# A change to a kernel

A Trainium2 kernel in raw Bass. Each change is traced through the code before it is run; then its result is given, and at the end why.

## The inputs

From the reference program:

~~~python
D_MODEL = 1024
BATCH = 1
SEQ = 256
DEPTH = 2
DEC_BATCH = 8
DEC_SEQ = 4
PAST_LEN = 2048
PAGE_SIZE = 128
GLA_HEADS = 4
GLA_DK = D_MODEL // 2
GLA_DV = D_MODEL
GLA_HDK = GLA_DK // GLA_HEADS
GLA_HDV = GLA_DV // GLA_HEADS
GLA_GATE_RANK = 16
GLA_TAU = 16.0
GLA_CHUNK = 64
GLA_SPLITS = [GLA_DK, 2 * GLA_DK, 2 * GLA_DK + GLA_DV, 2 * GLA_DK + 2 * GLA_DV]
GLA_IN = 2 * GLA_DK + 2 * GLA_DV + GLA_GATE_RANK
D_RNN = 1280
RG_BLOCKS = 8
RG_BLOCK = D_RNN // RG_BLOCKS
CONV_W = 4
RG_C = 8.0
PEER_HEADS = 8
PEER_NKEYS = 128
PEER_N = PEER_NKEYS * PEER_NKEYS
PEER_DQ = 256
PEER_DHALF = PEER_DQ // 2
PEER_TOPK = 16
PEER_TOKEN_BLOCK = 256
EPS = 1e-6
N_GLA = (DEPTH + 1) // 2
N_RG = DEPTH // 2
kernel_name = 'hybrid_gla_rglru_peer_step'
~~~

The reference program's inputs, by name, type and shape:

~~~text
x_prompt: float32 [1, 256, 1024]
x_sample: float32 [8, 4, 1024]
c_prompt: float32 [1, 1024]
c_sample: float32 [8, 1024]
state_gla: float32 [1, 8, 4, 128, 256]
state_rglru_h: float32 [1, 8, 1280]
state_rglru_conv: float32 [1, 8, 3, 1280]
ada_w: float32 [2, 1024, 6144]
ada_b: float32 [2, 6144]
norm_mix_g: float32 [2, 1024]
norm_ffn_g: float32 [2, 1024]
gla_w_in: float32 [1, 1024, 3088]
gla_w_gate2: float32 [1, 16, 512]
gla_b_gate: float32 [1, 512]
gla_onorm_g: float32 [1, 256]
gla_w_out: float32 [1, 1024, 1024]
rg_w_in: float32 [1, 1024, 2560]
rg_conv_w: float32 [1, 4, 1280]
rg_conv_b: float32 [1, 1280]
rg_w_a: float32 [1, 8, 160, 160]
rg_b_a: float32 [1, 1280]
rg_w_x: float32 [1, 8, 160, 160]
rg_b_x: float32 [1, 1280]
rg_lambda: float32 [1, 1280]
rg_w_out: float32 [1, 1280, 1024]
peer_w_q: float32 [2, 1024, 2048]
peer_sub_keys: float32 [2, 8, 2, 128, 128]
peer_u: float32 [2, 16384, 1024]
peer_v: float32 [2, 16384, 1024]
final_norm_g: float32 [1024]
~~~

## The kernel

This version passes the check below. Parts that the changes do not touch are left out, as marked.

~~~python
from contextlib import ExitStack
import concourse.bass as bass
from concourse import mybir
F32 = mybir.dt.float32
F32R = mybir.dt.float32r
U32 = mybir.dt.uint32
BF16 = mybir.dt.bfloat16
ALU = mybir.AluOpType
ACT = mybir.ActivationFunctionType
AX_X = mybir.AxisListType.X
P = 128
D = 1024
KD = D // P
SEQ = 256
NB, NT = 8, 4
T = SEQ + NB * NT
NSEQ = 1 + NB
EPS = 1e-6
HEADS, HDV = 4, 256
CH = 64
NCH = SEQ // CH
# ... lines 22 to 27 left out
GROUPS = SEQ // 2
LATE = GROUPS // 2
# ... lines 30 to 81 left out
MIX_ROW = {7: (2, 0), 9: (2, 1), 13: (3, 0), 15: (3, 1), 18: (4, 0), 19: (4, 1)}
# ... lines 83 to 107 left out
def build_step(nc, xt, ct, par, con, ada, gla_in, w_lr, w_gate2, gla_out, wq, keys, u_tab, u_rows, v_tab, rg_in, gates,
               rg_out, rg_tail, gla_state, h_state, conv_state,
               y_out, gla_p_out, gla_s_out, h_out, conv_p_out, conv_s_out):
    with ExitStack() as ctx:
        def sb(name, shape, dt=F32):
            return ctx.enter_context(nc.sbuf_tensor(name, shape, dt))
        def sem(name):
            return ctx.enter_context(nc.semaphore(name))
        hid_hi = sb("hid_hi", [P, KD, T], F32R)
        hid_lo = sb("hid_lo", [P, KD, T], F32R)
        raw = sb("raw", [P, RING, D])
        w_hi = sb("w_hi", [P, 2, D], F32R)
        w_lo = sb("w_lo", [P, 2, D], F32R)
# ... lines 121 to 124 left out
        mod = sb("mod", [P, 2, 6, KD, NSEQ])
        parm = sb("parm", [P, PAR_N])
        const = sb("const", [P, 2 * P])
        cond = sb("cond", [P, KD, NSEQ])
        coef = sb("coef", [P, KD, NSEQ])
# ... lines 130 to 133 left out
        def area(at, *dims, dt=F32, parts=P):
            n = 1
            for d in dims:
                n *= d
            v = arena[0:parts, at:at + n]
            if dt != F32:
                v = v.bitcast(dt)
            if len(dims) == 2:
                return v.rearrange("p (a b) -> p a b", a=dims[0])
            if len(dims) == 3:
                return v.rearrange("p (a b c) -> p a b c", a=dims[0], b=dims[1])
            return v
        acts = area(0, NKEY, SEQ)
        h_rep, mix_acc = area(32768, D), area(32768, D)
        picked = [area(33792 + D * b, D) for b in range(GRING)]
        v_rows = v_tab.rearrange("l i j d -> (l i j) d")
        x2 = area(0, KD, T)
# ... lines 151 to 176 left out
        q_own = area(6912, NB, P + NT)[:, :, 0:P].rearrange("p b (h t) -> p b h t", h=HEADS)[:, :, :, 0:NT]
# ... lines 178 to 187 left out
        mult = xb
# ... lines 189 to 193 left out
        tmp_s = area(20320, RT, NB, NT)
        hl_out = area(20640, RT, NSEQ)
# ... lines 196 to 203 left out
        pa_f = area(18816, SLOTS)
        pb_f = area(18944, SLOTS)
        pa = area(19072, SLOTS, dt=U32)
        pb = area(19200, SLOTS, dt=U32)
        slot = area(19328, 3, SLOTS)
        ssum = area(19712, 2, PH)
        scor = [area(19776, 16, NKEY), area(21824, 16, NKEY), area(23872, 4, NKEY)]
        cand = area(24384, PH, 256)
        val = area(26432, 16, TOPK)
        idx = area(26688, 16, TOPK, dt=U32)
        best = area(26944, PH, TOPK)
        slot_s = area(27072, 3, PICKS)
        pick_id, pick_w = sel_i[:, 0, SEQ:T].bitcast(U32), sel_i[:, 1, SEQ:T]
# ... lines 217 to 224 stand in the diff
        def ccol(name, parts=P):
            lo, hi = CON_COLS[name]
            return const[0:parts, lo:hi] if hi <= 2 * P else const_gla[0:parts, lo - 2 * P:hi - 2 * P]
        ident, iota = ccol("ident"), ccol("iota")
        pu = ctx.enter_context(nc.psum_tensor("pu", [P, 4, 512], F32))
        pm = ctx.enter_context(nc.psum_tensor("pm", [P, 4, 512], F32))
        raw_full = [sem(f"raw_full{s}") for s in range(RING)]
        hi_done = sem("hi_done")
        lo_done = sem("lo_done")
        split_used = sem("split_used")
        raw_used = sem("raw_used")
        gate_used = sem("gate_used")
        pu_evac = sem("pu_evac")
        x_ready = sem("x_ready")
        y_done = sem("y_done")
        inv_ready = sem("inv_ready")
        coef_ready = sem("coef_ready")
        smp_own = sem("smp_own")
        smp_ready = sem("smp_ready")
        smp_low = sem("smp_low")
        u_gelu = sem("u_gelu")
        u_prod = sem("u_prod")
        x_out = sem("x_out")
        x_back = sem("x_back")
# ... lines 249 to 254 stand in the diff
        hrep_done = sem("hrep_done")
        dot_ready = sem("dot_ready")
        dot_done = sem("dot_done")
        sgelu_ready = sem("sgelu_ready")
        swa_ready = sem("swa_ready")
        scaled_ready = sem("scaled_ready")
        mix_added = sem("mix_added")
        vec = sem("vec")
        act_own = sem("act_own")
        (consts_in, ones_set, cond_ready, side_in, sq_ready, sum_ready, mean_ready, root_ready, hid_ready, hh_ready,
         hl_ready) = [sem(n) for n in (
            "consts_in", "ones_set", "cond_ready", "side_in", "sq_ready", "sum_ready", "mean_ready", "root_ready",
            "hid_ready", "hh_ready", "hl_ready")]
        (lr_ready, lrt_ready, z_ready, absz_ready, minz_ready, log_ready, cum_ready, exps_ready, dend_ready,
         edend_ready, ke_ready, q_ready, qk_ready, tr_ready, tr_evac, sc_ready, sc_masked, qm_zero, qm_ready,
         kem_ready, os_ready, os_evac, o_ready, o_evac, ds_ready, s_new, st_in, st_used, stn_ready, st_out,
         omean_ready, oroot_ready, oinv_ready, osc_ready, otr_ready, og_ready, og_low, gla_p_done) = [sem(n) for n in (
# ... lines 272 to 276 left out
        (rg_side, conv_ready, tanh_ready, exp_a_ready, sqrt_ready, sp_ready, gelu_y, lame_ready, hs_ready, hg_ready) = [
            sem(n) for n in ("rg_side", "conv_ready", "tanh_ready", "exp_a_ready", "sqrt_ready", "sp_ready", "gelu_y",
                             "lame_ready", "hs_ready", "hg_ready")]
        (key_in, s_ready, s_evac, shift_ready, exp_ready, slot_ready, slot_t, sel_ready, oh_ready, oh_used,
         eq_ready, ob_act, ob_vec, abs_done, w_made, wh_ready, w_ready, lo_pool, ada_row_ready, ada_tr, mod_ready,
         out_ready, outs_done) = [sem(n) for n in (
# ... lines 283 to 288 left out
        TR = [("v0", 0, 2), ("v0", 1, 3), ("v0", 2, 0), ("v0", 3, 1), ("ke", 0, 2), ("kes", 0, 3), ("ke", 1, 0), ("ke", 2, 1),
# ... lines 290 to 292 left out
        O_BANK = [3, 2, 3, 2]
# ... lines 294 to 321 left out
        def _(sp_):
            for n, name in enumerate(order):
# ... lines 324 to 334 left out
                if name[:2] == "wq":
                    sp_.wait_ge(x_ready, KD + 2 * KD * int(name[2]))
# ... lines 337 to 345 left out
                elif name[:2] == "uv":
# ... lines 347 to 374 left out
                    sp_.dma_start(x2, x_keep).then_inc(x_back, 16)
# ... lines 376 to 386 left out
        def _(pool):
            def norm_samples(n, lay, j_shift):
# ... lines 389 to 400 left out
                pool.tensor_tensor(h_s, h_s, shift_s, ALU.add).then_inc(smp_ready, 1)
# ... lines 402 to 464 left out
            pool.memset(area(6912, NB * (P + NT)), 0.0).then_inc(qm_zero, 1)
# ... lines 466 to 505 left out
        def _(act):
            own = [0]
            def link(ins):
                own[0] += 1
                ins.then_inc(act_own, 1)
                act.wait_ge(act_own, own[0])
# ... lines 512 to 520 left out
            def ada_half(g, half, acc):
                if half == 0:
                    act.wait_ge(raw_used, KD * (g + 1))
                if g or half:
                    act.wait_ge(ada_tr, 2 * g + half)
                act.activation(ada_row[:], acc[:, half * P:half * P + P], ACT.Copy).then_inc(ada_row_ready, 1)
# ... lines 527 to 543 left out
            def high(s4, s2, full):
                act.wait_ge(raw_full[s4], full)
                act.activation(w_hi[:, s2, :], raw[:, s4, :], ACT.Copy).then_inc(hi_done, 1)
            def project(name, dest):
                total, m0, n0 = counts[name], SPLIT[name], STREAM[name]
                def group(i, first):
                    for s in range(2 if first else 0, 4):
                        act.wait_ge(split_used, i * 4 + (m0 + s - 1))
                        if not (first and s < 2):
                            act.activation(dest[:, i * 4 + (s - 2), :], pu[:, (s - 2) % 4, 0:T], ACT.Copy).then_inc(pu_evac, 1)
# ... lines 554 to 558 left out
                for s in range(2):
                    act.wait_ge(split_used, m0 + total - 1 + s)
                    act.activation(dest[:, total - 2 + s, :], pu[:, 2 + s, 0:T], ACT.Copy).then_inc(pu_evac, 1)
# ... lines 562 to 575 left out
            def square(n, kk):
                if n:
                    act.wait_ge(x_ready, (n - 1) * KD + kk + 1)
                act.activation(hid[:, kk, :], x[:, kk, :], ACT.Square).then_inc(sq_ready, 1)
            def norm_high(n, lay, j_shift):
                for kk in range(KD):
                    if kk == 2:
                        act.wait_ge(smp_ready, n + 1)
                        act.activation(hid_hi[:, :, SEQ:T], hid[:, :, SEQ:T], ACT.Copy).then_inc(hh_ready, 1)
                    act.wait_ge(hid_ready, n * KD + kk + 1)
                    if n == 0:
                        act.activation(hid_hi[:, kk, 0:SEQ], hid[:, kk, 0:SEQ], ACT.Copy).then_inc(hh_ready, 1)
                    else:
                        act.activation(hid_hi[:, kk, 0:SEQ], hid[:, kk, 0:SEQ], ACT.Identity,
                                       bias=mod[:, lay, j_shift, kk, 0:1]).then_inc(hh_ready, 1)
# ... lines 591 to 605 left out
            def peer(lay):
# ... lines 607 to 612 left out
                for n in range(9):
                    act.wait_ge(s_ready, lay * 9 + n + 1)
                    act.activation(scor[n // 4][:, 4 * (n % 4):4 * (n % 4) + 4, :],
                                   pm[:, n % 4, :].rearrange("p (a n) -> p a n", a=4), ACT.Copy).then_inc(s_evac, 1)
                act.wait_ge(hrep_ready, lay + 1)
                for half in range(2):
                    last = act.activation(h_rep[:, half * 512:half * 512 + 512], pm[:, 1 + half, :], ACT.Copy)
# ... lines 620 to 623 left out
                def gelu(tile, s):
                    act.activation(acts[:, bass.ds(tile, 1), :], pu[:, s % 4, 0:SEQ].unsqueeze(1),
                                   ACT.Gelu_apprx_tanh).then_inc(pu_evac, 1)
                def gelu_in_place(s):
                    act.activation(pu[:, s % 4, 0:SEQ], pu[:, s % 4, 0:SEQ], ACT.Gelu_apprx_tanh).then_inc(u_gelu, 1)
# ... lines 629 to 682 left out
                def weight_high(tile, s):
                    act.activation(hid_lo[:, s % 4, 0:SEQ].unsqueeze(1), acts[:, bass.ds(tile, 1), :], ACT.Copy).then_inc(wh_ready, 1)
                def v_step(c):
# ... lines 686 to 695 left out
                    if c == 2:
                        act.wait_ge(u_prod, (lay + 1) * LATE)
# ... lines 698 to 701 left out
                def sample_step(c):
                    for n in DOT_SUM_AT.get(c, ()):
                        act.wait_ge(dot_ready, lay * PICKS + n + 1)
                        act.activation(picked[n % GRING], picked[n % GRING], ACT.Copy,
# ... lines 706 to 709 left out
                    for n in MIX_SCALE_AT.get(c, ()):
# ... lines 711 to 713 left out
                        act.activation(src if n else mix_acc, src, ACT.Identity,
                                       scale=pick_wa[:, n:n + 1]).then_inc(scaled_ready, 1)
                if lay == 0:
# ... lines 717 to 720 left out
                    for n in range(LATE):
                        u_late_ada(n)
                else:
                    u_early(0, True)
                    for first, last, tt in ((1, 7, 0), (7, 10, 1), (10, 13, 2), (13, 16, None)):
                        with act.Fori(first, last) as i:
                            u_early(i, False)
                        if tt is not None:
                            softmax_exp(tt)
                    u_late(0, True)
                    with act.Fori(1, LATE // 4) as i:
                        u_late(i, False)
# ... lines 733 to 738 stand in the diff
            norm_root(0)
            ada_out(0, 2)
            for c in range(2):
                next_high(0, c)
            norm_high(0, 0, 0)
            def evac(n):
                act.wait_ge(tr_ready, n + 1)
                kind, c, bank = TR[n]
                rows, width = 64, 256 if kind == "kes" else 512
                dst = {"v0": lambda: v_tok[:, c, 0:512], "v1": lambda: v_tok[:, c, 512:1024], "ke": lambda: ke_tok[:, c, :],
                       "vs": lambda: v_s, "kes": lambda: ke_s}[kind]()
                act.activation(dst, pm[0:rows, bank, 0:width], ACT.Copy).then_inc(tr_evac, 1)
            def o_copy(c):
                act.wait_ge(o_ready, c + 1)
                act.activation(o_sq[c], pm[:, O_BANK[c], :], ACT.Square)
                act.activation(o_tok[c], pm[:, O_BANK[c], :], ACT.Copy).then_inc(o_evac, 1)
            def gate_step(j):
                if j == 5:
                    act.wait_ge(lr_ready, 1)
                    act.activation(lr_t, pm[0:RANK, 0, 0:T], ACT.Copy).then_inc(lrt_ready, 1)
# ... lines 759 to 776 left out
            def out_tile(t):
                act.wait_ge(split_used, SPLIT["gla_in"] + t + 1)
                act.activation(proj[:, t, :], pu[:, t % 2, 0:T], ACT.Copy if t < 16 else ACT.Silu).then_inc(pu_evac, 1)
            for j in range(24):
# ... lines 781 to 784 left out
                if j in MIX_ROW:
                    g, half = MIX_ROW[j]
                    ada_half(g, half, pu[:, ADA_BANK[g], :])
# ... lines 788 to 792 left out
                if j == 20:
# ... lines 794 to 796 left out
                    act.activation(o_sq[NCH], pu[:, 3, 0:HDV], ACT.Square)
                    act.activation(o_s, pu[:, 3, 0:HDV], ACT.Copy).then_inc(os_evac, 1)
# ... lines 799 to 801 left out
                if j == 22:
# ... lines 803 to 807 left out
                    for n in range(2 * NCH + 1):
                        part = o_s if n == 2 * NCH else o_tok[n // 2][:, n % 2 * HDV:n % 2 * HDV + HDV]
                        act.activation(part, part, ACT.Identity, scale=o_root[:, n:n + 1]).then_inc(osc_ready, 1)
# ... lines 811 to 816 left out
            for kk in range(KD):
                if kk == 3:
                    act.wait_ge(og_ready, KD + 2)
                    act.activation(hid_hi[:, :, SEQ:T], gt[:, :, SEQ:T], ACT.Copy).then_inc(hh_ready, 1)
                act.wait_ge(og_ready, OG_AT[kk] + 1)
                act.activation(hid_hi[:, kk, 0:SEQ], gt[:, kk, 0:SEQ], ACT.Copy).then_inc(hh_ready, 1)
# ... lines 823 to 841 left out
            for gate, (dst, bias) in enumerate(((g_r, "b_a"), (g_i, "b_x"))):
                for o in range(RT):
                    act.wait_ge(gate_used, gate * RT + o + 1)
                    act.activation(dst[:, o, :], pu[:, (gate * RT + o) % 4, 0:T], ACT.Sigmoid,
# ... lines 846 to 853 left out
            for s in (2, 3):
                act.wait_ge(split_used, m2 + s - 1)
                act.activation(rows[:, 14 + s, :], pu[:, s - 2, 0:T], ACT.Copy).then_inc(pu_evac, 1)
# ... lines 857 to 860 left out
            for s in (2, 3):
                act.wait_ge(split_used, m2 + s + 1)
                act.activation(rows[:, 16 + s, :], pu[:, s, 0:T], ACT.Copy).then_inc(pu_evac, 1)
# ... lines 864 to 869 left out
            act.activation(hid_hi[:], yb[:, 0:KD, :], ACT.Copy).then_inc(hh_ready, 1)
# ... lines 871 to 879 left out
        def _(pe):
            mm = pe.matmul
# ... lines 882 to 902 left out
            def ada_turn(g, half, turned):
                pe.wait_ge(ada_row_ready, 2 * g + half + 1)
                pe.transpose(turned[:, half * P:half * P + P], ada_row[:], ident).then_inc(ada_tr, 1)
# ... lines 906 to 914 left out
            def turn(g, half):
                ada_turn(g, half, pu[:, ADA_BANK[g], 2 * P:4 * P])
# ... lines 917 to 929 left out
            def project(name, norm=None):
# ... lines 931 to 936 left out
                def group(i, first):
                    for s in range(4):
# ... lines 939 to 941 left out
                        for kk in range(KD):
                            if first and s == 0 and norm is not None:
                                pe.wait_ge(hl_ready, LOW_BEFORE[name] + kk + 1)
                            last = three(pu[:, s, 0:T], slice(kk * P, kk * P + P), kk, hid_hi[:, kk, :], hid_lo[:, kk, :], s, KD)
# ... lines 946 to 949 left out
            def peer(lay):
# ... lines 951 to 953 left out
                for n in range(9):
                    if n >= 4:
                        pe.wait_ge(s_evac, lay * 9 + n - 3)
                    if n < 8:
                        for a in range(4):
                            hp = 4 * (n % 4) + a
                            last = mm(pm[:, n % 4, a * P:a * P + P], qp[:, hp, (n // 4) * P:(n // 4) * P + P], key[:, hp, :],
                                      start=True, stop=True)
                    else:
                        for hp in range(16):
                            at = hp // 4 * 32
                            last = mm(pm[at:at + 32, 0, (hp % 4) * P:(hp % 4) * P + P], qp[:, hp, SEQ:T], key[:, hp, :],
# ... lines 966 to 968 left out
                for kk in range(KD):
                    for g in range(4):
                        last = mm(pm[g * 32:g * 32 + 32, 1 + kk // 4, kk % 4 * P:kk % 4 * P + P], hid[:, kk, SEQ:T], ident,
# ... lines 972 to 975 left out
                def turn_slots(tt):
# ... lines 977 to 980 left out
                    for a in range(3):
                        last = pe.transpose(pm[:, tt, a * P:a * P + P], slot[:, a, :], ident)
                    last.then_inc(slot_t, 1)
                def u_high(s):
                    for kk in range(KD):
                        mm(pu[:, s, 0:SEQ], w_hi[:, s % 2, kk * P:kk * P + P], hid_hi[:, kk, 0:SEQ], start=(kk == 0), stop=False)
                        mm(pu[:, s, 0:SEQ], w_hi[:, s % 2, kk * P:kk * P + P], hid_lo[:, kk, 0:SEQ], start=False, stop=False)
                def u_low(s, s2):
                    for kk in range(KD):
                        last = mm(pu[:, s, 0:SEQ], w_lo[:, s2, kk * P:kk * P + P], hid_hi[:, kk, 0:SEQ], start=False,
# ... lines 991 to 1001 left out
                def u_late(i, s, first):
# ... lines 1003 to 1005 left out
                    else:
                        pe.wait_ge(u_prod, i * 4 + (lay * LATE + s - 3))
                    u_high(s % 4)
                    for r in range(2):
                        g = i * 8 + (g0 + 2 * s + r)
                        if r == 0:
                            pe.wait_ge(ob_vec, i * 4 + (lay * LATE + s + 1))
# ... lines 1013 to 1016 left out
                        for t in range(2):
                            mm(pm[:, 2 + r, t * P:t * P + P], oh_b[:, r, t, :], oh_hi[:, r, t, :], start=True, stop=False)
                            last = mm(pm[:, 2 + r, t * P:t * P + P], oh_b[:, r, t, :], oh_lo[:, r, t, :], start=False,
# ... lines 1020 to 1023 left out
                if lay == 0:
# ... lines 1025 to 1031 left out
                    for n in range(LATE):
                        ada_step(EARLY + n, pm[:, 0, :], pm[:, 1, :])
                        u_late(0, n, n < 4)
                else:
                    for first, last, tt in ((0, 7, 0), (7, 13, 1)):
                        with pe.Fori(first, last) as i:
                            for s in range(4):
                                u_early(i, s)
                        turn_slots(tt)
                    for c in range(52, EARLY):
                        u_early(c // 4, c % 4, c < POOL_LOWS)
                    for s in range(4):
                        u_late(0, s, True)
                    with pe.Fori(1, LATE // 4) as i:
                        for s in range(4):
                            u_late(i, s, False)
                def v_four(i, first=False, final=False):
                    for s in range(4):
# ... lines 1050 to 1073 stand in the diff
            pe.wait_ge(cond_ready, 1)
            for bank in range(4):
                mm(pu[:, bank, 0:2 * P], ones, const[:], start=True, stop=True)
            ada_sums("ada_a", 0)
            pe.wait_ge(mod_ready, 2)
            def turns(n):
                kind, c, bank = TR[n]
                if n >= 4:
                    pe.wait_ge(tr_evac, TR_AFTER[n])
                at = slice(c * CH, c * CH + CH)
                if kind in ("v0", "v1"):
                    for a in range(4):
                        last = pe.transpose(pm[0:CH, bank, a * P:a * P + P], vt[:, (kind == "v1") * 4 + a, at], ident)
                elif kind == "ke":
                    for a in range(4):
                        last = pe.transpose(pm[0:CH, bank, a * P:a * P + P], k_end[:, a, at], ident)
                else:
                    for h in range(HEADS):
                        rows = slice(h // 2 * 32, h // 2 * 32 + 32)
                        for e in range(2 if kind == "vs" else 1):
                            col = (h % 2 * 2 + e) * P if kind == "vs" else h % 2 * P
                            src = vt[:, 2 * h + e, SEQ:T] if kind == "vs" else k_end[:, h, SEQ:T]
                            last = mm(pm[rows, bank, col:col + P], src, ident, start=True, stop=True)
                last.then_inc(tr_ready, 1)
            def chunk_out(c):
                bank = O_BANK[c]
                for p in range(2):
                    for hh in range(2):
                        h = 2 * p + hh
                        last = mm(pm[hh * CH:hh * CH + CH, bank, p * HDV:p * HDV + HDV], sc[:, c * HEADS + h, :],
                                  v_tok[:, c, h * HDV:h * HDV + HDV], start=(p == 0), stop=(c == 0), skip_group_check=True)
                if c:
                    pe.wait_ge(s_new, HEADS * c)
                    for p in range(2):
                        for hh in range(2):
                            h = 2 * p + hh
                            last = mm(pm[hh * CH:hh * CH + CH, bank, p * HDV:p * HDV + HDV], q[:, h, c * CH:c * CH + CH],
                                      s_pr[:, h, :], start=False, stop=True, skip_group_check=True)
                last.then_inc(o_ready, 1)
            def chunk_state(c):
                for h in range(HEADS):
                    last = mm(pm[:, h // 2, (h % 2) * HDV:(h % 2 + 1) * HDV], ke_tok[:, c, h * P:h * P + P],
                              v_tok[:, c, h * HDV:(h + 1) * HDV], start=True, stop=True)
                last.then_inc(ds_ready, 1)
            def sample_out():
                for h in range(HEADS):
                    mm(pu[h * 32:h * 32 + 32, 3, 0:HDV], sc_s[:, h, :], v_s[:, h % 2 * HDV:h % 2 * HDV + HDV],
                       start=True, stop=False, skip_group_check=True)
                for b in range(NB):
                    for h in range(HEADS):
                        last = mm(pu[h * 32:h * 32 + 32, 3, 0:HDV], q_m[:, b, h * 32:h * 32 + 32],
                                  s_in[:, b, h * HDV:h * HDV + HDV], start=False, stop=(b == NB - 1), skip_group_check=True)
                last.then_inc(os_ready, 1)
            def sample_state(b, banks):
                pe.wait_ge(kem_ready, b + 1)
                for hh in range(2):
                    for p in range(2):
                        last = mm(banks[:, p, hh * HDV:hh * HDV + HDV], ke_m[b][p * 32:p * 32 + 32, hh * P:hh * P + P],
                                  v_s[p * 32:p * 32 + 32, hh * HDV:hh * HDV + HDV], start=True, stop=True)
                last.then_inc(st_used, 1)
            def gla_piece(j):
                if j == 3:
                    pe.wait_ge(side_in, 32)
                    for kk in range(KD):
                        last = mm(pm[0:RANK, 0, 0:T], lr_w[:, kk, :], hid[:, kk, :], start=(kk == 0), stop=(kk == KD - 1))
                    last.then_inc(lr_ready, 1)
                if j == 4:
                    pe.wait_ge(lrt_ready, 1)
                    for h in range(HEADS):
                        last = mm(pm[:, h, 0:T], gate2[:, h * P:h * P + P], lr_t, start=True, stop=True)
# ... lines 1144 to 1157 left out
                if j == 15:
                    pe.wait_ge(qk_ready, 1)
                    pe.wait_ge(tr_evac, 8)
                    for c in range(NCH):
                        for h in range(HEADS):
                            mm(pm[0:CH, c // 2, ((c % 2) * 4 + h) * CH:((c % 2) * 4 + h + 1) * CH],
                               k[:, h, c * CH:(c + 1) * CH], q[:, h, c * CH:(c + 1) * CH], start=True, stop=True)
                    for h in range(HEADS):
                        rows = slice(h // 2 * 32, h // 2 * 32 + 32)
                        last = mm(pm[rows, 2, h % 2 * 32:h % 2 * 32 + 32], k[:, h, SEQ:T], q[:, h, SEQ:T], start=True, stop=True)
# ... lines 1168 to 1194 left out
                if j == 21:
# ... lines 1196 to 1199 left out
                    sample_state(4, pu[:, 2:4, :])
                if j == 22:
                    pe.wait_ge(stn_ready, HEADS * 5)
                    for n, (p, e) in enumerate(((0, 0), (0, 1), (1, 0), (1, 1))):
                        pe.wait_ge(osc_ready, 2 * NCH - 1 + p)
                        for c in range(NCH):
                            last = pe.transpose(o_turned[n][:, c * P:c * P + P], o_tok[c][:, p * HDV + e * P:p * HDV + e * P + P],
                                                ident)
# ... lines 1208 to 1234 left out
            for c in range(KD):
                pe.wait_ge(lo_done, LOWS["gla_out"] + c + 1)
                if c >= 4:
                    pe.wait_ge(x_ready, c - 3)
# ... lines 1239 to 1260 left out
            for c in range(8):
                gate, sg, part = c // 4, c // 2 % 2, c % 2
# ... lines 1263 to 1274 left out
            for c in range(4):
                pe.wait_ge(lo_done, LOWS["rg_in2"] + c + 1)
                pe.wait_ge(pu_evac, BANKED["rg_in2"] + c - 3)
                chunk(pu[:, c, 0:T], c % 2).then_inc(split_used, 1)
# ... lines 1279 to 1281 left out
            for o in range(KD):
# ... lines 1283 to 1285 left out
                else:
                    pe.wait_ge(x_ready, 2 * KD + o - 3)
# ... lines 1288 to 1302 left out
        def _(dve):
            own = [0]
            tt_, ts, stt = dve.tensor_tensor, dve.tensor_scalar, dve.scalar_tensor_tensor
            def link(ins):
                own[0] += 1
                ins.then_inc(vec, 1)
                dve.wait_ge(vec, own[0])
            def bc(v, *shape):
                for axis in range(len(v.shape), len(shape)):
                    v = v.unsqueeze(axis)
                return v.to_broadcast(list(shape))
            def samples(v):
                return v[:, :, SEQ:T].rearrange("p k (b t) -> p k b t", b=NB)
            def low(m, s4, s2, l2=None):
                dve.wait_ge(hi_done, m + 1)
                tt_(w_lo[:, s2 if l2 is None else l2, :], raw[:, s4, :], w_hi[:, s2, :].bitcast(F32), ALU.subtract).then_inc(lo_done, 1)
# ... lines 1319 to 1327 left out
            def moving_low(src, name):
                dve.wait_ge(hh_ready, HIGH_BEFORE[name] + 1)
                tt_(hid_lo[:], src, hid_hi[:].bitcast(F32), ALU.subtract).then_inc(hl_ready, 1)
            def norm_inverse(n):
                dve.wait_ge(sum_ready, n + 1)
                ts(mean, pm[:, 0, 0:T], 1.0 / D, EPS, ALU.mult, ALU.add).then_inc(mean_ready, 1)
# ... lines 1334 to 1337 left out
                stt(root, newt, 1.5, root, ALU.add, ALU.mult).then_inc(inv_ready, 1)
# ... lines 1339 to 1343 left out
            def norm_apply(n, lay, j_shift):
# ... lines 1345 to 1359 left out
                for kk in range(KD):
                    if n == 0:
                        ts(hid[:, kk, 0:SEQ], hid[:, kk, 0:SEQ], shift(kk), None, ALU.add).then_inc(hid_ready, 1)
# ... lines 1363 to 1372 left out
            def residual(kk, mixed, x_in, lay, j_gate):
                stt(x[:, kk, 0:SEQ], mixed[:, 0:SEQ], mod[:, lay, j_gate, kk, 0:1], x_in[:, kk, 0:SEQ], ALU.mult, ALU.add)
                part = newt[:, kk * 32:kk * 32 + 32]
                link(tt_(part.rearrange("p (b t) -> p b t", b=NB), mixed[:, SEQ:T].rearrange("p (b t) -> p b t", b=NB),
                         bc(mod[:, lay, j_gate, kk, 1:NSEQ], P, NB, NT), ALU.mult))
                tt_(x[:, kk, SEQ:T], x_in[:, kk, SEQ:T], part, ALU.add).then_inc(x_ready, 1)
            def state_sample(b, banks):
                dve.wait_ge(os_ready, 1)
                dve.wait_ge(st_used, b + 1)
                for h in range(HEADS):
                    s_v, end = s_in[:, b, h * HDV:(h + 1) * HDV], SEQ + b * NT + NT - 1
                    stt(s_v, s_v, e_pos[:, h, end:end + 1], banks[:, h // 2, h % 2 * HDV:h % 2 * HDV + HDV], ALU.mult,
                        ALU.add).then_inc(stn_ready, 1)
# ... lines 1386 to 1409 left out
            def mods(first, last):
                for g in range(first, last):
# ... lines 1412 to 1414 left out
                    tt_(mod[:, g // 6, g % 6].rearrange(by_half, half=2), turned[:, :, :, 0:NSEQ],
                        bc(pcol("ada_b", g * KD, g * KD + KD), P, KD, NSEQ).rearrange(by_half, half=2),
                        ALU.add).then_inc(mod_ready, 1)
            def route(lay, tt):
# ... lines 1419 to 1441 left out
                for which, src in enumerate((pa_f, pb_f)):
                    link(tt_(onek[:, 0:slots_n], bc(src[:, 0:slots_n], P, slots_n, TOPK), place, ALU.is_equal))
# ... lines 1444 to 1446 left out
                    link(dve.tensor_reduce(sl[:, which, :], onek[:, 0:slots_n], AX_X, ALU.add))
                dve.wait_ge(exp_ready, lay * 3 + tt + 1)
                link(dve.tensor_reduce(ssum[:, 0, 0:heads_n], by_head, AX_X, ALU.add))
                link(dve.reciprocal(ssum[:, 1, 0:heads_n], ssum[:, 0, 0:heads_n]))
                last = tt_(by_head, by_head, bc(ssum[:, 1, 0:heads_n], P, heads_n, TOPK), ALU.mult)
# ... lines 1452 to 1455 left out
            def peer(lay):
# ... lines 1457 to 1463 left out
                m0, n0, u0, g0, l0 = SPLIT[name], lay * NKEY, BANKED[name], lay * GROUPS, lay * LATE
                link(ts(pa_f[:, 0:PICKS], slot_s[:, 0, :], float(NKEY), float(lay * NKEY * NKEY), ALU.mult, ALU.add))
                link(tt_(pa_f[:, 0:PICKS], pa_f[:, 0:PICKS], slot_s[:, 1, :], ALU.add))
# ... lines 1467 to 1489 left out
                def product(tile, s):
                    one = acts[:, bass.ds(tile, 1), :]
                    tt_(one, one, pu[:, s % 4, 0:SEQ].unsqueeze(1), ALU.mult).then_inc(u_prod, 1)
                def u_late(i, s, slot, first=False, final=False):
# ... lines 1494 to 1503 left out
                    for r in range(2):
# ... lines 1505 to 1509 left out
                        elif r == 0:
                            dve.wait_ge(u_prod, i * 4 + (l0 + s))
                        times_g(i, 2 * s + r, r)
                def weight_low(tile, n, s):
                    dve.wait_ge(wh_ready, n + 1)
                    tt_(hid_lo[:, 4 + s % 4, 0:SEQ].unsqueeze(1), acts[:, bass.ds(tile, 1), :],
                        hid_lo[:, s % 4, 0:SEQ].bitcast(F32).unsqueeze(1), ALU.subtract).then_inc(w_ready, 1)
# ... lines 1517 to 1521 left out
                def sample_step(c):
# ... lines 1523 to 1528 left out
                    if c == SPROD_AT:
                        link(dve.tensor_reduce(sum4, ident.rearrange("p (g t) -> p t g", g=4), AX_X, ALU.add))
                        dve.wait_ge(sgelu_ready, lay + 1)
                        tt_(pick_wa, pick_g, pick_w, ALU.mult).then_inc(swa_ready, 1)
                    for n in MIX_ADD_AT.get(c, ()):
                        if n:
# ... lines 1535 to 1537 left out
                            tt_(mix_acc, mix_acc, picked[(PICKS + n) % GRING], ALU.add).then_inc(mix_added, 1)
# ... lines 1539 to 1545 left out
                if lay == 0:
                    for n in range(LATE):
                        u_late(0, n, u_load(0, EARLY + n)[0], first=(n == 0), final=(n == LATE - 1))
                else:
                    for s in range(4):
                        u_late(0, s, s, first=(s == 0))
                    with dve.Fori(1, LATE // 4 - 1) as i:
                        for s in range(4):
                            u_late(i, s, s)
                    for s in range(4):
                        u_late(LATE // 4 - 1, s, s, final=(s == 3))
                low(m0 + NKEY, 0, 0)
                weight_low(0, n0, 0)
                dve.wait_ge(w_made, g0 + GROUPS)
                dve.wait_ge(u_gelu, l0 + LATE)
                product(NKEY - 1, 3)
                for c in range(NKEY):
                    v_step(c)
                    sample_step(c)
# ... lines 1565 to 1576 stand in the diff
            dve.wait_ge(mod_ready, 2)
            norm_coef(0, pcol("mix_g", 0, KD), 0, 0)
            for c in range(2):
                next_low(0, c)
            norm_apply(0, 0, 0)
            def state_chunk(c):
                dve.wait_ge(ds_ready, c + 1)
                if c:
                    dve.wait_ge(o_ready, c + 1)
                    dve.wait_ge(s_new, HEADS * c)
                for h in range(HEADS):
                    add, end = pm[:, h // 2, (h % 2) * HDV:(h % 2 + 1) * HDV], c * CH + CH - 1
                    if c == 0:
                        dve.tensor_copy(s_pr[:, h, :], add).then_inc(s_new, 1)
                    else:
                        stt(s_pr[:, h, :], s_pr[:, h, :], e_pos[:, h, end:end + 1], add, ALU.mult, ALU.add).then_inc(s_new, 1)
            def out_sums(c):
                if c < NCH:
                    dve.wait_ge(o_evac, c + 1)
                    return dve.tensor_reduce(o_sum[:, 2 * c:2 * c + 2], o_sq[c].rearrange("p (a d) -> p a d", a=2), AX_X, ALU.add)
                dve.wait_ge(os_evac, 1)
                return dve.tensor_reduce(o_sum[:, 2 * c:2 * c + 1], o_sq[c].unsqueeze(1), AX_X, ALU.add)
            def gla_step(j):
                if j == 3:
                    dve.memset(sc_s, 0.0)
                if j == 7:
                    dve.wait_ge(absz_ready, 1)
                    for h in range(HEADS):
                        last = ts(decay[:, h, :], pm[:, h, 0:T], pcol("b_gate", h, h + 1), 0.0, ALU.add, ALU.min)
# ... lines 1606 to 1610 left out
                if j == 10:
                    for h in range(HEADS):
                        last = dve.tensor_tensor_scan(decay[:, h, :], ccol("keep"), decay[:, h, :], 0.0, ALU.mult, ALU.add)
                    last.then_inc(cum_ready, 1)
                if j == 11:
                    dve.wait_ge(cum_ready, 1)
                    for h in range(HEADS):
# ... lines 1618 to 1621 left out
                        last = tt_(k_end[:, h, SEQ:T].rearrange("p (b t) -> p b t", b=NB),
                                   s4[:, :, NT - 1:NT].to_broadcast([P, NB, NT]), s4, ALU.subtract)
                    last.then_inc(dend_ready, 1)
                if j == 12:
                    dve.wait_ge(exps_ready, 1)
                    dve.wait_ge(pu_evac, 8)
                    stt(q, q, float(P) ** -0.5, e_pos, ALU.mult, ALU.mult).then_inc(q_ready, 1)
# ... lines 1629 to 1635 left out
                if j == 17:
# ... lines 1637 to 1640 left out
                    for p in range(2):
                        rows = slice(p * 32, p * 32 + 32)
# ... lines 1643 to 1651 left out
                if j == 22:
                    out_sums(NCH)
                    link(out_sums(3))
                    ts(o_mean, o_sum, 1.0 / HDV, EPS, ALU.mult, ALU.add).then_inc(omean_ready, 1)
# ... lines 1656 to 1658 left out
                    link(stt(o_tmp, o_tmp, -0.5, o_mean, ALU.mult, ALU.mult))
                    stt(o_root, o_tmp, 1.5, o_root, ALU.add, ALU.mult).then_inc(oinv_ready, 1)
                if j == 23:
                    state_sample(3, pm[:, 0:2, :])
                    state_sample(4, pu[:, 2:4, :])
# ... lines 1664 to 1668 left out
            def gated(kk):
# ... lines 1670 to 1674 left out
                stt(tile, turned, pcol("onorm_g", e, e + 1), tile, ALU.mult, ALU.mult).then_inc(og_ready, 1)
# ... lines 1676 to 1682 left out
            for e in range(2):
                turned = pm[:, 0, e * P:e * P + P].rearrange("p (h t) -> p h t", h=HEADS)
                tile = gt.rearrange("p (h e) t -> p h e t", e=2)[:, :, e, SEQ:T]
                stt(tile, turned, pcol("onorm_g", e, e + 1), tile, ALU.mult, ALU.mult).then_inc(og_ready, 1)
            hh0 = HIGH_BEFORE["gla_out"]
            for kk in range(KD):
                if kk == 1:
                    dve.wait_ge(hh_ready, hh0 + 4)
                    tt_(hid_lo[:, :, SEQ:T], gt[:, :, SEQ:T], hid_hi[:, :, SEQ:T].bitcast(F32), ALU.subtract).then_inc(og_low, 1)
                dve.wait_ge(hh_ready, hh0 + kk + (1 if kk < 3 else 2))
                tt_(hid_lo[:, kk, 0:SEQ], gt[:, kk, 0:SEQ], hid_hi[:, kk, 0:SEQ].bitcast(F32), ALU.subtract).then_inc(hl_ready, 1)
# ... lines 1694 to 1703 left out
            def conv_tile(o):
                dve.wait_ge(pu_evac, BANKED["rg_in"] + o + 1)
                link(ts(xc[:, o, :], xb[:, o, :], cw[:, 3 * RT + o:3 * RT + o + 1], pcol("conv_b", o, o + 1),
                        ALU.mult, ALU.add))
                for tap in range(3):
                    back = 3 - tap
                    link(stt(xc[:, o, back:SEQ], xb[:, o, 0:SEQ - back], cw[:, tap * RT + o:tap * RT + o + 1],
# ... lines 1711 to 1753 left out
            dve.tensor_copy(hl_out[:, :, 1:NSEQ], samples(g_r)[:, :, :, NT - 1]).then_inc(hs_ready, 1)
# ... lines 1755 to 1763 left out
            for kk in range(KD):
                stt(hid[:, kk, :], x[:, kk, :], pcol("final_g", kk, kk + 1), root, ALU.mult, ALU.mult).then_inc(out_ready, 1)
# ... lines 1766 to 1769 left out
def kernel(**inputs):
# ... lines 1771 to 1775 left out
        kk, n = a.shape[0] // P, a.shape[1] // P
        return a.reshape(kk, P, n, P).transpose(2, 1, 0, 3).reshape(n, P, kk * P)
    def cols(a):
# ... lines 1779 to 1789 left out
    for name, v in (("ident", np.eye(P)), ("iota", np.tile(np.arange(P), (P, 1))), ("keep", np.tile(keep, (P, 1))),
                    ("causal", np.triu(np.ones((CH, CH)))),
                    ("sample_causal", np.tile(np.triu(np.ones((32, 32))) * (seq_of[:, None] == seq_of[None]), (2, 1))),
                    ("seq_mask", np.tile(seq_of[:, None] == np.arange(NB)[None], (2, 1)))):
# ... lines 1794 to 1845 left out
~~~

## The check

Each version is built for the chip and then run in the instruction-level simulator with its race detector on. The run must end, and the outputs must be finite and agree with the reference within bounds. A version can fail by a data race, a semaphore race, a deadlock, NaN or inf, wrong values, a read of memory that it has not written, or a refusal by the build. The simulator fills memory that was never written with NaN and refuses most reads of bytes that still belong to an earlier tile.

## Change 1, to the kernel above

~~~diff
--- before.py
+++ after.py
@@ -217,8 +217,9 @@
         pick_u, pick_g, pick_wa, sum4 = [ada_row[:, n * PICKS:n * PICKS + PICKS] for n in range(4)]
         oh_b = w_lo[:, 0, 0:512].rearrange("p (g t n) -> p g t n", g=2, t=2)
         oh_hi = w_lo[:, 0, 512:1024].rearrange("p (g t n) -> p g t n", g=2, t=2)
-        def v_out(kk):
-            return (pm, pu)[kk // 4][:, kk % 4, 0:T]
+        def v_turned(kk):
+            return pu[:, kk % 4, kk // 4 * SEQ:kk // 4 * SEQ + SEQ]
+        v_tok_out = area(4096, 4, 512)
         def pcol(name, a=0, b=None):
             lo, hi = PAR_COLS[name]
             return parm[:, lo + a:hi if b is None else lo + b]
@@ -249,6 +250,11 @@
         preset = sem("preset")
         o_turned = [pm[:, 2, :], pm[:, 3, :], pu[:, 2, :], pu[:, 3, :]]
         v_bank = sem("v_bank")
+        v_evac_act = sem("v_evac_act")
+        v_evac_vec = sem("v_evac_vec")
+        v_turn = sem("v_turn")
+        s_mix = sem("s_mix")
+        xs_ready = sem("xs_ready")
         picked_in = [sem(f"picked_in{b}") for b in range(GRING)]
         ids_ready = sem("ids_ready")
         hrep_ready = sem("hrep_ready")
@@ -733,6 +739,9 @@
                 for c in range(NKEY):
                     v_step(c)
                     sample_step(c)
+                for half in range(2):
+                    act.wait_ge(v_bank, lay * 3 + 2 * half + 1)
+                    act.activation(v_tok_out[:, 2 * half, :], pm[:, 2 * half, :], ACT.Copy).then_inc(v_evac_act, 1)
             for kk in range(KD):
                 square(0, kk)
             root_table()
@@ -1050,24 +1059,35 @@
                         pe.wait_ge(lo_done, i * 4 + (l0 + NKEY - POOL_LOWS + s + 1))
                         pe.wait_ge(w_ready, i * 4 + (n0 + s + 1))
                         start, stop = first and s == 0, final and s == 3
-                        for kk in range(KD):
-                            if start and kk >= 4:
-                                pe.wait_ge(u_prod, (lay + 1) * LATE + kk - KD + 1)
-                            out, cols = v_out(kk)[:, 0:SEQ], slice(kk * P, kk * P + P)
-                            mm(out, w_hi[:, s % 2, cols], hid_lo[:, s, 0:SEQ], start=start, stop=False)
-                            mm(out, w_hi[:, s % 2, cols], hid_lo[:, 4 + s, 0:SEQ], start=False, stop=False)
-                            last = mm(out, w_lo[:, s % 2, cols], hid_lo[:, s, 0:SEQ], start=False, stop=stop)
-                            if stop and kk < KD - 1:
+                        for bank in range(4):
+                            out, cols = pm[:, bank, :], slice(bank // 2 * 512, bank // 2 * 512 + 512)
+                            tok = slice(bank % 2 * P, bank % 2 * P + P)
+                            mm(out, hid_lo[:, s, tok], w_hi[:, s % 2, cols], start=start, stop=False)
+                            mm(out, hid_lo[:, 4 + s, tok], w_hi[:, s % 2, cols], start=False, stop=False)
+                            last = mm(out, hid_lo[:, s, tok], w_lo[:, s % 2, cols], start=False, stop=stop)
+                            if stop and bank < 3:
                                 last.then_inc(v_bank, 1)
                         last.then_inc(split_used, 1)
                 v_four(0, first=True)
                 with pe.Fori(1, NKEY // 4 - 1) as i:
                     v_four(i)
                 pe.wait_ge(mix_added, (lay + 1) * (PICKS - 1))
+                pe.wait_ge(u_prod, (lay + 1) * LATE)
                 for kk in range(KD):
-                    mm(v_out(kk)[:, SEQ:T], mix_acc[:, kk * P:kk * P + P], sum4, start=False, stop=True,
-                       skip_group_check=True)
+                    last = mm(pu[:, 3, kk * 32:kk * 32 + 32], mix_acc[:, kk * P:kk * P + P], sum4, start=True, stop=True)
+                last.then_inc(s_mix, 1)
                 v_four(NKEY // 4 - 1, final=True)
+                pe.wait_ge(xs_ready, lay + 1)
+                for half in range(2):
+                    pe.wait_ge(v_evac_act, 2 * lay + half + 1)
+                    pe.wait_ge(v_evac_vec, 2 * lay + half + 1)
+                    for a in range(4):
+                        if half:
+                            pe.wait_ge(x_ready, (2 * lay + 1) * KD + a + 1)
+                        for tb in range(2):
+                            last = pe.transpose(v_turned(half * 4 + a)[:, tb * P:tb * P + P],
+                                                v_tok_out[:, half * 2 + tb, a * P:a * P + P], ident)
+                        last.then_inc(v_turn, 1)
             pe.wait_ge(ones_set, 1)
             for kk in range(KD):
                 square_sum(0, kk)
@@ -1565,12 +1585,22 @@
                 dve.wait_ge(x_back, 16 * (lay + 1))
                 if lay == 0:
                     dve.wait_ge(mod_ready, 12)
-                for kk in range(KD):
-                    if kk < KD - 1:
-                        dve.wait_ge(v_bank, lay * (KD - 1) + kk + 1)
+                dve.wait_ge(s_mix, lay + 1)
+                by_seq = "p k (b t) -> p k b t"
+                part = area(33792, KD, NB * NT)
+                link(tt_(part.rearrange(by_seq, b=NB), pu[:, 3, 0:256].rearrange("p (k b t) -> p k b t", k=KD, b=NB),
+                         bc(mod[:, lay, 5, :, 1:NSEQ], P, KD, NB, NT), ALU.mult))
+                tt_(x[:, :, SEQ:T], x2[:, :, SEQ:T], part, ALU.add).then_inc(xs_ready, 1)
+                for half in range(2):
+                    if half == 0:
+                        dve.wait_ge(v_bank, lay * 3 + 2)
                     else:
                         dve.wait_ge(split_used, m0 + 2 * NKEY)
-                    residual(kk, v_out(kk), x2, lay, 5)
+                    dve.tensor_copy(v_tok_out[:, 2 * half + 1, :], pm[:, 2 * half + 1, :]).then_inc(v_evac_vec, 1)
+                for kk in range(KD):
+                    dve.wait_ge(v_turn, lay * KD + kk + 1)
+                    stt(x[:, kk, 0:SEQ], v_turned(kk), mod[:, lay, 5, kk, 0:1], x2[:, kk, 0:SEQ], ALU.mult,
+                        ALU.add).then_inc(x_ready, 1)
             dve.wait_ge(consts_in, 80)
             norm_inverse(0)
             mods(0, 2)
~~~

### Trace

1. The diff, in order.
 - Names: `v_out` goes; `v_turned(kk)` = `pu[:, kk % 4, kk // 4 * 256 : +256]`; `v_tok_out` = arena columns 4096 to 6143.
 - Five new semaphores.
 - ACT: two PSUM copies, pm banks 0 and 2, at the end of `peer`.
 - PE: the V matmuls become token-major into pm banks 0 to 3; the sample mix goes to `pu[:, 3, 0:256]`; 16 transposes go to pu.
 - DVE: the sample residual comes early, then copies of pm banks 1 and 3, then eight `stt` residuals.

2. V matmul shapes. The old product was `w_hi` (128 keys x 128 features) against `hid_lo` (keys x 256 tokens), giving features x tokens. The new one is `hid_lo[:, s, tok]` (keys x 128 tokens) against 512 columns of `w_hi`, giving tokens x features. Bank 0: tokens 0-127, features 0-511. Bank 1: tokens 128-255, same features. Banks 2 and 3: features 512-1023. Each output is 512 fp32, one 2 KiB bank, which is the Trainium skill's limit for one matmul. All three products (high-high, low-high, high-low) remain. `start` fires once per bank at the first s, and one group owns each bank, so no clear falls on another group's bits.

3. Do the first starts overwrite live pm data? Banks 2 and 3 last held the one-hot products; DVE consumes those in `times_g` before `weight_low(0, n0, 0)`, and PE waits `w_ready`. Banks 0 and 1 held, among others, scores, the turned slots and, in layer 0, the modulation sums; the removed code also started its kk = 0..3 groups in pm banks 0 to 3 after these waits, and a bank-level conflict does not depend on the columns. The late modulation lines are left out; the printed order puts all `u_late` DVE work before `w_ready`.

4. The removed `u_prod` waits guarded pu for kk 4..7. pu is now untouched until the mix, which has `pe.wait_ge(u_prod, (lay + 1) * LATE)`. The old maximum, at kk = 7, was the same number. `product(NKEY - 1, 3)` is the last reader, on `pu[:, 3]`, and its increment supplies the last count. `u_gelu` writes feed those products. pu is free there.

5. Mix. PE waits `mix_added` at the same place, then eight matmuls write 32 columns each, `start=True`. Each start clears bits of bank 3, but each block is a single matmul, so the cleared bits cost no sum. The last increments `s_mix`. DVE reads after `s_mix` at lay + 1. Mapping: column kk*32 + b*4 + t, read as `p (k b t)`, agrees. The `mod` operand is P x 8 x 8 broadcast over 4: three free dims. `mods` already uses three free dims in a DVE `tensor_tensor`, and only one tensor input is in PSUM. Legal.

6. Could DVE's wait on `s_mix` deadlock? It comes after `v_step(127)` and all sample steps, so every `mix_added` and `w_ready` has been issued. PE's final `v_four` needs nothing from later DVE code. The waits run forward only.

7. `part` is at 33792 to 34047, inside `picked[0]`. Does a gather or ACT scale still use it? `s_mix` follows `mix_added` at its full count, and DVE adds wait for ACT's scaled rows by their design. Next-layer gathers need ids from a later DVE route. The add reading `part` comes after `link`, which waits for the write to complete. `x2` is covered by the retained `x_back` wait.

8. Is x's sample region still in use at this earlier point? The location of x is left out. At this point ACT and DVE have finished all `acts`, selection and pick work; PE is still running on `hid_lo`, `w_hi`, `w_lo`. Nothing printed shows x among those.

9. Evacuation counts. Per layer `v_bank` gets three increments (banks 0, 1, 2). ACT waits 3*lay + 1 for bank 0 and 3*lay + 3 for bank 2; DVE waits 3*lay + 2 for bank 1 and `split_used` m0 + 256 for bank 3. Layer 1: 4, 6, 5. The Trainium skill states that matmuls complete in program order, so each count names its bank. ACT, DVE and PE are on different pm banks at those times.

10. `v_tok_out` overlays acts tiles 16 to 23. Their last readers are `weight_high` on ACT and `weight_low` on DVE; PE's final matmuls wait on `w_ready`, and `v_bank` follows. x2 ends at column 2303, clear of 4096. No overlap.

11. Transposes, layer 0. Half 0 waits `xs_ready` 1, so DVE has read bank 3's mix. It waits `v_evac_act` 1 and `v_evac_vec` 1, so blocks 0 and 1 are written. a = 0..3 fill `pu[:, a, 0:256]`, incrementing `v_turn` to 4. Half 1 needs counts 2 and 2. Would it hit bank a while DVE reads kk = a? `x_ready` is 8 after the mixer; PE waits 8 + a + 1, reached when `stt` for kk = a completes. For layer 1 the base is 24, with wait 25 + a. Closed by that wait.

12. The transposed block: source `v_tok_out[:, half*2 + tb, a*P:...]` is tokens of block tb, feature tile half*4 + a; destination columns tb*128. DVE waits `v_turn` lay*8 + kk + 1, in the same kk order. Values match the old feature-major residual. ACT and DVE copies to fp32 and the fp32 transposes add no narrowing.

13. `x_ready` still rises eight per peer. It no longer marks the sample add, but PE emits `v_turn` only after `xs_ready`, and each `x_ready` follows `v_turn`, so readers of `x[:, kk, SEQ:T]` are ordered behind that add.

14. The next pm writer is the norm sum, behind squares and `x_ready`, hence behind all evacuations. The next projections into pu sit behind the norm, which needs kk = 7. Left-out prefetches into arena columns 4096 to 6143 cannot be judged from printed lines.

15. Forecast. The riskiest access is the half-1 transpose into a bank DVE has just been reading, closed by `x_ready` at (2*lay + 1)*KD + a + 1. No count or mapping disagrees; the residue of doubt is in unprinted aliases of x and the arena. A pass is expected.

Verdict before the run: it passes the check (chance of passing: 86 in 100).

### Result

The version passed the check. It also gave the right result on a Trainium2 chip.

## Why change 1 passed

A near version failed with a data race:

~~~text
PsumBankConflict: PSUM bank conflict (core 0): DVE READ(pu) and the earlier PE WRITE(pu) both use PSUM bank 0, partitions 0-31, and nothing orders them: the earlier instruction is PE instruction #7020 and engine DVE is only synchronized with PE instructions through #7018.
Prior Instruction I-12598 :  PE Matmult out=[dt.float32@pu_set+384:[[2048, 128], [1, 128]]] in=[dt.float32@const_set:[[256, 128], [1, 128]], dt.float32@arena_set+4736:[[36864, 128], [1, 128]]] start_tensor_calc=True stop_tensor_calc=True is_transpose=True tile_size=(128, 128) tile_position=(0, 0)  update:S[v_turn]++1
[cut]
~~~

From that version to this one:

~~~diff
--- before.py
+++ after.py
@@ -219,5 +219,5 @@
         oh_hi = w_lo[:, 0, 512:1024].rearrange("p (g t n) -> p g t n", g=2, t=2)
         def v_turned(kk):
-            return pu[:, kk // 2, kk % 2 * SEQ:kk % 2 * SEQ + SEQ]
+            return pu[:, kk % 4, kk // 4 * SEQ:kk // 4 * SEQ + SEQ]
         v_tok_out = area(4096, 4, 512)
         def pcol(name, a=0, b=None):
@@ -1083,4 +1083,6 @@
                     pe.wait_ge(v_evac_vec, 2 * lay + half + 1)
                     for a in range(4):
+                        if half:
+                            pe.wait_ge(x_ready, (2 * lay + 1) * KD + a + 1)
                         for tb in range(2):
                             last = pe.transpose(v_turned(half * 4 + a)[:, tb * P:tb * P + P],
~~~

The riskiest place is `pu` during the transposes, where PE fills `v_turned(kk)` while DVE's `stt` reads earlier tiles. The deciding rule comes from the PSUM skill page, and the message agrees: two engines collide on the same bank × quadrant even at disjoint columns.

The near version mapped `kk // 2`, so kk 0 and 1 shared bank 0 with no wait between them. Its message names a PE transpose at `pu`+384 from arena 4736. 384 = 256 + 128 is kk 1, tb 1; 4736 = 4096 + 512 + 128 is block 1, a = 1. DVE was ordered only through #7018, likely the second transpose of kk 0, and its read is likely the `stt` for kk 0, since the message does not name it.

In this version `kk % 4` gives kk 0 to 3 four different banks. A bank is reused only by kk + 4, after `pe.wait_ge(x_ready, (2 * lay + 1) * KD + a + 1)`. The count entering the layer's peer is 8 (lay 0) or 24 (lay 1), so waits of 9 to 12 and 25 to 28 each need the `stt` of kk = a to finish. `xs_ready` orders the read of the mix in bank 3 before the kk 3 transpose.

The new map without the wait, and the wait without the new map, were not run.

The trace in hindsight. Step 11 decided it: it asked whether half 1 writes bank a while DVE reads kk = a, and closed that with `x_ready` at 8 + a + 1 and 25 + a, which recount correctly. The four-bank spread of half 0 stands in its "a = 0..3 fill `pu[:, a, 0:256]`", but it did not say that neighbouring kk in one bank would collide.



Steps 3 (`times_g`), 7 ("by their design"), 8 (where x lives) and 14 (norm and prefetches) rest on left-out lines. The simulator pass settles the doubts about aliases of x and the arena for the simulator; the chip run is known only to have given the right result.

To carry over. When PE output is staged through PSUM tiles that another engine reads, list which tiles share a bank, not only which share columns, and find for each bank reuse the wait that follows the other engine's last read.
